# A change to a kernel

A Trainium2 kernel in raw Bass. Each change is traced through the code before it is run; then its result is given, and at the end why.

## The inputs

From the reference program:

~~~python
D_MODEL = 1024
BATCH = 1
SEQ = 256
DEPTH = 2
D_FF = 2816
CHUNK = 128
A_GROUPS = 4
A_GROUP_CH = 128
A_HALF = A_GROUPS * A_GROUP_CH
N_HEADS = 8
HEAD_DIM = 64
ATT_W = N_HEADS * HEAD_DIM
IDX_HEADS = 8
IDX_DIM = 64
TOPK_MAX = 256
Q_BLOCK = 128
ROPE_THETA = 10000.0
EPS = 1e-6
SPLIT_SIZES = (A_HALF, A_HALF, ATT_W, ATT_W, ATT_W, IDX_HEADS * IDX_DIM, IDX_DIM, IDX_HEADS, D_MODEL, D_MODEL)
SPLIT_POINTS = tuple(int(v) for v in np.cumsum(SPLIT_SIZES)[:-1])
N_IN = int(sum(SPLIT_SIZES))
N_HEADS_2 = 4
BRANCH_WIDTH = N_HEADS_2 * HEAD_DIM
N_BRANCHES = 4
RMS_EPS = 1e-6
DSW_PATTERNS = ((128, 1), (512, 4), (2048, 16))
MLA_Q_RANK = 192
MLA_KV_RANK = 128
MLA_NOPE_DIM = 64
MLA_ROPE_DIM = 32
MLA_V_DIM = 64
NSA_CMP_BLOCK = 32
NSA_CMP_STRIDE = 16
NSA_CMP_HIDDEN = 128
NSA_SEL_BLOCK = 64
NSA_TOP_N = 16
NSA_WINDOW = 512
NSA_KV_DIM = 64
NSA_FORCE_SCORE = 1e9
N_ALIBI_HEADS = 8
D_IN = sum(w for _, w in IN_SPLITS)
_drawn_inputs = setup_inputs
def setup_inputs(seed=0):
    out = dict(first_inputs(seed))
    for name, value in second_inputs(seed + 1).items():
        if name != "x":
            out[name + "_2"] = value
    return out
def setup_inputs(seed=0):
    import zlib
    import numpy as np
    out = dict(_drawn_inputs(seed))
    spreads = {}
    factors = {'b_gate': 7.769,
     'gmlp_ln_g': 4.687,
     'gmlp_ln_b': 8.0,
     'mla_q_norm_2': 8.0,
     'mla_kv_norm_2': 7.045,
     'nsa_pos_2': 4.08,
     'nsa_b1_2': 8.0,
     'nsa_b2_2': 8.0,
     'b_merge_2': 8.0}
    for name, (base, spread) in spreads.items():
        noise = np.random.default_rng([zlib.crc32(name.encode()), seed]).standard_normal(out[name].shape)
        drawn = base * np.exp(spread * noise) if base else spread * noise
        out[name] = __import__('jax').numpy.asarray(drawn.astype(out[name].dtype))
    for name, factor in factors.items():
        out[name] = (out[name] * factor).astype(out[name].dtype)
    return out
~~~

## The kernel

This version passes the check below. Parts that the changes do not touch are left out, as marked.

~~~python
from contextlib import ExitStack
import numpy as np
import concourse.bass as bass
from concourse import mybir
ALU = mybir.AluOpType
ACT = mybir.ActivationFunctionType
AX = mybir.AxisListType
F32 = mybir.dt.float32
F16 = mybir.dt.float16
BF16 = mybir.dt.bfloat16
P = 128
D = 1024
T = 256
TT = T // P
DEPTH = 2
DK = D // P
FF = 2816
FK = FF // P
# ... lines 19 to 21 left out
PACK = 384
HD = 64
# ... lines 24 to 27 left out
SLOTS = 6
SLOT = 2048
HALF = 1024
STAGES = ("F0", "A0", "F1", "F2", "A1", "F3", "B0", "B1")
# ... lines 32 to 34 left out
FFNS = ("F0", "F1", "F2", "F3")
MIX_A = ("A0", "A1")
MIX_B = ("B0", "B1")
# ... lines 38 to 44 stand in the diff
    out = []
    for s in STAGES:
# ... lines 47 to 50 left out
        elif s in MIX_A:
# ... lines 52 to 61 left out
        elif s in MIX_B:
# ... lines 63 to 83 left out
    place, size, split, last = {}, [], [], []
    first = [("F0", "gate", 0), ("F0", "up", 0), ("F0", "gate", 1), ("F0", "up", 1)]
    for b, key in enumerate(first):
        place[key] = [(k // 4, k % 4 * 4 * P + b * P) for k in range(DK)]
    size, split, last = [SLOT, SLOT], [True, True], [(first[3], True), (first[3], False)]
    used = SLOT
    stage = "F0"
    for key, kt, width, kind, end in weight_pieces():
        if key in first:
# ... lines 93 to 107 left out
PLACE, SIZE, SPLIT, LAST = lay_chunks()
# ... lines 109 to 119 left out
        elif s in MIX_A:
# ... lines 121 to 124 left out
        elif s in MIX_B:
# ... lines 126 to 161 left out
def span(t):
    return slice(0, T) if t == 2 else slice(t * P, t * P + P)
# ... lines 164 to 167 left out
def after(s):
    return STAGES[STAGES.index(s) + 1]
def sections(widths):
    at, out = 0, {}
    for name, w in widths:
        out[name] = (at, at + w)
# ... lines 174 to 183 stand in the diff
class Signal:
# ... lines 185 to 190 left out
    def by(self, key):
        assert self.keys[self.n] == key, (self.sem.name, self.keys[self.n], key)
        self.n += 1
        return self.sem
    def at(self, key):
        return self.sem, self.count[key]
# ... lines 197 to 199 left out
    def link(self, ins):
        ins.then_inc(self.sem, 1)
        self.n += 1
        self.eng.wait_ge(self.sem, self.n)
def build(nc, x_in, w_in, par_in, gm_in, grow_in, const_in, out):
    ctx = ExitStack()
    with ctx:
        def sb(name, shape, dtype=F32):
            return ctx.enter_context(nc.sbuf_tensor(name, shape, dtype))
        def signal(name, keys):
            return Signal(nc, ctx, name, keys)
        ring = sb("ring", [P, SLOTS, SLOT])
        w_high = ring[:, :, :].bitcast(BF16).rearrange("p s (n two) -> p s n two", two=2)[:, :, :, 1]
        w_low = sb("w_low", [P, SLOTS, SLOT], F16)
        xT = sb("xT", [P, DK, T])
        hP = sb("hP", [P, DK, 2, T], F16)
        con = sb("con", [P, NCONST])
        par = sb("par", [P, NPAR])
        gm = sb("gm", [P, NGM])
        both_gains = sb("both_gains", [P, DK])
# ... lines 220 to 222 left out
        ones = sb("ones", [P, P])
        eps = sb("eps", [P, 2])
        sq = sb("sq", [P, 2, T])
        acc = sb("acc", [P, T])
        rcol = sb("rcol", [P, 2, TT])
        WORK = 21200
        work = sb("work", [P, WORK])
        ps = ctx.enter_context(nc.psum_tensor("ps", [P, 8, 512], F32))
        def area(at, *shape):
            n = int(np.prod(shape))
            assert at + n <= WORK, (at, n)
            v = work[:, at:at + n]
            if len(shape) == 2:
                v = v.rearrange("p (a b) -> p a b", a=shape[0])
            if len(shape) == 3:
                v = v.rearrange("p (a b c) -> p a b c", a=shape[0], b=shape[1])
            return v, at + n
# ... lines 240 to 242 left out
        def const(name, h=None):
            a, b = CONST[name]
            v = con[:, a:b]
            return v if h is None else v.rearrange("p (h n) -> p h n", h=h)
        def param(name):
            a, b = PAR[name]
            return par[:, a:b]
        def gmlp(name):
            a, b = GM[name]
# ... lines 252 to 257 stand in the diff
        sums, e = area(e, TT, 4)
        shared = e
# ... lines 260 to 272 left out
        tanh_g, e = area(e, 2 * DK, T)
# ... lines 274 to 280 stand in the diff
        d_qkT, e = area(e, 4, T)
# ... lines 282 to 307 left out
        rope_b2, _ = area(e, 4, T)
# ... lines 309 to 313 left out
        out_r, _ = area(e, TT)
        first_sq, _ = area(16384, DK, T)
        first_so_far = ps[:, 0, :].rearrange("p (n t) -> p n t", n=2)
        sq_n, e = area(16384, 2, T)
        acc_n, _ = area(e, T)
        x_landed = [ctx.enter_context(nc.semaphore(f"x_landed{i}")) for i in range(4)]
        par_landed = ctx.enter_context(nc.semaphore("par_landed"))
        ident_landed = ctx.enter_context(nc.semaphore("ident_landed"))
        con_landed = ctx.enter_context(nc.semaphore("con_landed"))
# ... lines 323 to 329 left out
        split = signal("split", [(c, h) for c in range(NCHUNK) for h in range(len(SPLITS[c]))])
        done = signal("done", tile_order())
        chunk_done = signal("chunk_done", [c for c in range(NCHUNK) if LAST[c][1]])
        x_done = signal("x_done", [k for s in STAGES[1:] for k in half_keys(s)])
        half_done = signal("half_done", [(s, n) for s in STAGES[:-1] for n in range(HEAD[after(s)], DK)])
        set_up = signal("set_up", ["memory"])
        halved = signal("halved", ["bias"])
        squared = signal("squared", [k + (i,) for s in norms[1:] for k in half_keys(s) for i in range(STREAMS[s])])
# ... lines 338 to 344 stand in the diff
        rooted = signal("rooted", by_half)
# ... lines 346 to 352 left out
        high = signal("high", [(s, k, t) for s in inner for t in norm_spans(s) for k in range(DK)])
# ... lines 354 to 361 left out
        gained = signal("gained", OUT_GROUPS)
# ... lines 363 to 368 stand in the diff
        mixers = [s for s in STAGES if s in MIX_A + MIX_B]
# ... lines 370 to 414 left out
        cmp_mixed = signal("cmp_mixed", MIX_B)
        stick_scores = signal("stick_scores", MIX_B)
# ... lines 417 to 422 stand in the diff
        stick_mixed = signal("stick_mixed", MIX_B)
        merge_tanh = signal("merge_tanh", [(s, br, n) for s in MIX_B for br in range(4) for n in range(DK)])
# ... lines 425 to 445 left out
        with nc.Block() as block:
            @block.sync
            def _(sp):
                def chunk(c):
                    if c >= SLOTS:
                        end, runs_on = LAST[c - SLOTS]
                        sp.wait_ge(*(chunk_done.at(c - SLOTS) if runs_on else done.at(end)))
                    a = HALF if c == 0 else 0
                    sp.dma_start(ring[:, c % SLOTS, a:SIZE[c]], w_in[:, START[c] + a:START[c + 1]]
                                 ).then_inc(slot_landed[c % SLOTS], 16)
                for i in range(2):
                    sp.dma_start(xT[:, 2 * i:2 * i + 2, :], x_in[:, 2 * i:2 * i + 2, :]).then_inc(x_landed[i], 16)
# ... lines 458 to 464 stand in the diff
                        sp.wait_ge(*done.at(("A0", "out", DK - 1)))
                        sp.dma_start(gm[:, :], gm_in[1]).then_inc(gm_landed, 16)
                    if c == PLACE["F3", "gate", 8][0][0]:
                        sp.wait_ge(*done.at(("A1", "out", DK - 1)))
                        sp.dma_start(gm[:, 0:D], grow_in).then_inc(gm_landed, 16)
# ... lines 470 to 475 left out
            def _(pool):
# ... lines 477 to 491 left out
            def _(pe):
                seen = set()
                def weights(c, a, b):
                    for h, (first, end) in enumerate(SPLITS[c]):
                        if first < b and a < end and (c, h) not in seen:
                            seen.add((c, h))
                            pe.wait_ge(*split.at((c, h)))
# ... lines 499 to 501 left out
                def step(bank, key, k, kt, rhs, m=P, ends=True):
                    c, a = PLACE[key][k]
                    weights(c, a, a + m)
                    slot = c % SLOTS
                    nc.tensor.matmul(bank, w_high[:, slot, a:a + m], rhs(k, 0), start=(k == 0), stop=False)
                    nc.tensor.matmul(bank, w_high[:, slot, a:a + m], rhs(k, 1), start=False, stop=False)
                    mm = nc.tensor.matmul(bank, w_low[:, slot, a:a + m], rhs(k, 0), start=False, stop=(k == kt - 1))
                    if ends and k == kt - 1:
                        mm.then_inc(done.by(key), 1)
                    elif ends and LAST[c] == (key, True) and PLACE[key][k + 1][0] != c:
                        mm.then_inc(chunk_done.by(c), 1)
                    return mm
                def tile(bank, key, kt, rhs, m=P):
                    for k in range(kt):
                        step(bank, key, k, kt, rhs, m)
# ... lines 517 to 528 left out
                    return nc.tensor.matmul(bank, column.to_broadcast([P, P]), const("ident"), start=True, stop=True)
# ... lines 530 to 536 left out
                def norm_spread(s, t):
                    pe.wait_ge(*inverted.at((s, t)))
                    over_rows(ps[:, ROOT_BANK[t], 0:P], rcol[:, 1, t:t + 1]).then_inc(spread.by((s, t)), 1)
                def first_tiles(s, keys):
                    for t in norm_spans(s):
                        for k in range(DK):
                            pe.wait_ge(*low.at((s, k, t)))
                            for b, key in enumerate(keys):
                                step(ps[:, b, span(t)], key, k, DK, lambda k, part: hP[:, k, part, span(t)], ends=(t > 0))
                            if t == 0 and k == 1:
                                norm_sums(s, 1)
                            if t == 0 and k == 4:
# ... lines 549 to 552 left out
                def first_norm(s):
                    idle_work(WARM[0])
# ... lines 555 to 567 stand in the diff
                    pe.wait_ge(*inverted.at((s, 2)))
# ... lines 569 to 572 left out
                def last_tiles(s, kind, kt, rhs, sums_at, spread_at):
# ... lines 574 to 579 left out
                    for n in range(HEAD[nxt], DK):
                        pe.wait_ge(*x_done.at(half_of(nxt, LATE_BANK[n], 0)))
                        for k in range(kt):
                            step(ps[:, LATE_BANK[n], 0:P], (s, kind, n), k, kt, lambda k, part: rhs(k, part)[:, P:T])
                            i += 1
                            if i == sums_at:
# ... lines 586 to 610 stand in the diff
                        for n in range(4):
                            step(ps[:, n, 0:T], (s, "out", n), k, DK, lambda k, part: z[:, k, part, :])
                    last_tiles(s, "out", DK, lambda k, part: z[:, k, part, :], 9, 20)
                def product_tok(s, z):
                    def steps(g, k):
# ... lines 616 to 618 left out
                        slot, at_rest = c % SLOTS, (lambda part: z[:, k, part, span(t)])
# ... lines 620 to 651 left out
                            mm = nc.tensor.transpose(ps[:, 4 + h, a:a + P], probs[:, h, a:a + P], const("ident"))
# ... lines 653 to 740 left out
                def mixer_b(s):
# ... lines 742 to 820 left out
                        tile(ps[:, b, 0:T], (s, "merge", br, n), DK, h_part)
# ... lines 822 to 900 left out
                    for h in range(4):
                        q, k = head(d_qkT, 0, h), head(d_qkT, 2, h)
                        nc.tensor.matmul(ps[:, 4 + h, 0:T], k[:, 0:P], q, start=True, stop=True)
                        mm = nc.tensor.matmul(ps[:, 4 + h, T:PACK], k[:, P:T], q[:, P:T], start=True, stop=True)
# ... lines 905 to 916 stand in the diff
                    mix_values(lambda t, h: d_v[:, t, h * HD:h * HD + HD]).then_inc(stick_mixed.by(s), 1)
# ... lines 918 to 942 left out
            def _(act):
# ... lines 944 to 958 left out
                def root(s, t):
                    act.wait_ge(*stat_done.at((s, t)))
                    sums_x = ps[:, ROOT_BANK[t], P:P + 1]
                    if s == "B0":
                        act.wait_ge(*offset.at((s, t)))
                        nc.scalar.activation(rcol[:, 0, t:t + 1], ps[:, ROOT_BANK[t], P + 1:P + 2], ACT.Sqrt, scale=1.0 / D,
                                             bias=small_eps[:, t:t + 1])
# ... lines 966 to 970 left out
                def high_part(s, k, t):
                    act.wait_ge(*normed.at((s, k, t)))
                    nc.scalar.activation(hP[:, k, 0, span(t)], ps[:, RAW_BANK[k % 2], wide_as(t)], ACT.Copy
                                         ).then_inc(high.by((s, k, t)), 1)
                def first_norm(s):
                    for i in (0, 2, 1):
                        act.wait_ge(x_landed[i], 16)
# ... lines 978 to 987 stand in the diff
                    nc.scalar.preload_act_table(ACT.Sqrt)
# ... lines 989 to 993 left out
# ... lines 994 to 1007 stand in the diff
# ... lines 1008 to 1012 left out
# ... lines 1013 to 1024 stand in the diff
                    act.wait_ge(*shifts_ready.at((s, u)))
                    for h in range(4):
                        for t, (a, b) in enumerate(HALVES):
                            ins = nc.scalar.activation(ps[:, 4 + h, a:b], ps[:, 4 + h, a:b], ACT.Exp,
                                                       scale=scale, bias=negmax[:, t, h:h + 1], accum_out=sums[:, t, h:h + 1])
# ... lines 1030 to 1110 left out
                def mixer_b(s):
# ... lines 1112 to 1169 left out
                    def merge(br, n):
                        p = DK * br + n
                        b = PAIR_B[p]
                        act.wait_ge(*done.at((s, "merge", br, n)))
                        if p < 4:
                            act.wait_ge(*taken(s, GATES_B[4 + p]))
                        elif p < 28:
                            act.wait_ge(*merged.at((s, (p - 4) // DK, (p - 4) % DK)))
                        else:
                            act.wait_ge(*z_raw.at((s, n - 4)))
                        at = DEPTH * 2 * DK + 4 * DK * l + p
                        nc.scalar.activation(sig2[:, p % 4, :], ps[:, b, 0:T], ACT.Tanh, scale=0.5, bias=half_bias[:, at:at + 1]
                                             ).then_inc(merge_tanh.by((s, br, n)), 1)
# ... lines 1183 to 1225 left out
                    nc.scalar.activation(cmp_pT[0:NCMP, :, :].rearrange("p (b h) t -> p b (h t)", b=2), ps[0:NCMP, 6:8, :],
                                         ACT.Copy).then_inc(cmp_copied.by(s), 1)
# ... lines 1228 to 1230 left out
                    act.wait_ge(*stick_z.at(s))
# ... lines 1232 to 1237 stand in the diff
                    merge(2, 1), merge(2, 2)
# ... lines 1239 to 1253 left out
                def last_norm():
                    nc.scalar.preload_act_table(ACT.Sqrt)
                    for t in range(TT):
# ... lines 1257 to 1263 left out
                        nc.scalar.activation(out_root[:, t:t + 1], out_sq[:, t, i:i + 1], ACT.Sqrt, scale=1.0 / D,
                                             bias=out_rest[:, t:t + 1]).then_inc(out_rooted.by(t), 1)
                        act.wait_ge(*out_inverted.at(t))
                        act.wait_ge(*gained.at(groups[-1]))
                        nc.scalar.activation(outs[:, t, 512:D], outs[:, t, 512:D], ACT.Copy, scale=out_r[:, t:t + 1]
# ... lines 1269 to 1278 stand in the diff
                    if s == "F0":
# ... lines 1280 to 1289 left out
            def _(dve):
                chain = Chain(nc, ctx, dve, "dve_chain")
                def add_square(s, n, t):
                    for i in range(STREAMS[s]):
# ... lines 1294 to 1300 left out
                        if n < DK - 1:
                            ins = nc.vector.tensor_tensor(a[:, span(t)] if n == DK - 2 else so_far, q[:, n % 2, span(t)], so_far, ALU.add)
                        else:
                            ins = nc.vector.tensor_tensor(a[:, span(t)], last_square(s, t, i), a[:, span(t)], ALU.add)
                        ins.then_inc(summed.by((s, n, t, i)), 1)
                def invert(s, t):
                    if s == "B0":
                        dve.wait_ge(*stat_done.at((s, t)))
                        nc.vector.tensor_scalar(small_eps[:, t:t + 1], ps[:, ROOT_BANK[t], P:P + 1], EPS / D, EPS * EPS,
                                                ALU.mult, ALU.add).then_inc(offset.by((s, t)), 1)
                    dve.wait_ge(*rooted.at((s, t)))
# ... lines 1312 to 1318 stand in the diff
                    elif t == 1:
                        dve.wait_ge(*low.at((s, k + 6, 0)))
                    nc.vector.scalar_tensor_tensor(ps[:, RAW_BANK[k % 2], wide_as(t)], x, g, r, ALU.mult, ALU.mult
                                                   ).then_inc(normed.by((s, k, t)), 1)
                def low_part(s, k, t):
                    dve.wait_ge(*high.at((s, k, t)))
                    nc.vector.tensor_tensor(hP[:, k, 1, span(t)], ps[:, RAW_BANK[k % 2], wide_as(t)], hP[:, k, 0, span(t)], ALU.subtract
                                            ).then_inc(low.by((s, k, t)), 1)
                def row_tiles(s, t):
                    scaled(s, 0, t)
                    for k in range(1, DK):
                        scaled(s, k, t)
                        low_part(s, k - 1, t)
# ... lines 1332 to 1349 stand in the diff
                                            ).then_inc(halved.by("bias"), 1)
                def update(s, kind, n, t, scale):
                    if t == 0:
                        dve.wait_ge(*half_done.at((s, n)))
                    else:
# ... lines 1355 to 1365 stand in the diff
                                                ).then_inc(hid_raw.by((s, j)), 1)
# ... lines 1367 to 1393 left out
                def updates_out(s, scale):
# ... lines 1395 to 1405 left out
                    add_square(nxt, 4, 1)
# ... lines 1407 to 1425 stand in the diff
                        low_part(nxt, k - 1, 0)
                    low_part(nxt, DK - 1, 0)
                    row_tiles(nxt, 1)
                def rotate(s, t, rows, bank, cos, sin, product):
                    dve.wait_ge(*swapped.at((s,) + t))
                    nc.vector.tensor_tensor(product, ps[rows, bank, 0:T], cos, ALU.mult).then_inc(cos_done.by((s,) + t), 1)
# ... lines 1432 to 1444 left out
                def normalise(s, u, gate=None):
# ... lines 1446 to 1452 left out
                    for t, (a, b) in enumerate(HALVES):
                        r = sums[:, t, :].rearrange("p (h o) -> p h o", o=1).to_broadcast([P, 4, b - a])
                        ins = nc.vector.tensor_tensor(probs[:, :, a:b], ps[:, 4:8, a:b], r, ALU.mult)
                    ins.then_inc(probs_ready.by((s, u)), 1)
                def mixer_a(s):
# ... lines 1458 to 1473 left out
                    def top_rounds(count, first=False):
                        for i in range(count):
                            for t, (a, b) in enumerate(HALVES):
                                if first and i == 0:
                                    dve.wait_ge(*scored.at((s, 7, t)))
                                ins = nc.vector.max(top8[:, 8 * t:8 * t + 8], score[:, a:b])
                            chain.link(ins)
                            for t, (a, b) in enumerate(HALVES):
                                ins = nc.vector.match_replace(score[:, a:b], top8[:, 8 * t:8 * t + 8], score[:, a:b], TAKEN)
                            chain.link(ins)
# ... lines 1484 to 1502 left out
                    for p in range(4):
                        head_score(2 * p), head_score(2 * p + 1)
# ... lines 1505 to 1515 stand in the diff
# ... lines 1516 to 1559 left out
                def mixer_b(s):
# ... lines 1561 to 1604 left out
                    def merge(br, n):
                        p = DK * br + n
                        b = PAIR_B[p] + 1
                        dve.wait_ge(*done.at((s, "prod", br, n)))
                        dve.wait_ge(*merge_tanh.at((s, br, n)))
                        ins = nc.vector.scalar_tensor_tensor(ps[:, b, 0:T] if br else z2[:, n, :], sig2[:, p % 4, :], 1.0,
                                                             ps[:, b, 0:T], ALU.add, ALU.mult)
                        if br == 0:
                            ins.then_inc(merged.by((s, br, n)), 1)
                            return
                        chain.link(ins)
                        dve.wait_ge(*merged.at((s, min(br, 3) - 1, n)))
                        ins = nc.vector.tensor_tensor(z2[:, n, :] if br < 3 else ps[:, b, 0:T], z2[:, n, :], ps[:, b, 0:T], ALU.add)
                        if br < 3:
                            ins.then_inc(merged.by((s, br, n)), 1)
                        else:
                            ins.then_inc(z_raw.by((s, n)), 1)
# ... lines 1622 to 1704 left out
                    for odd in range(2):
                        ins = nc.vector.scalar_tensor_tensor(
# ... lines 1707 to 1727 left out
                    chain.link(nc.vector.scalar_tensor_tensor(probs, ps[:, 4:8, 0:PACK], scale, before, ALU.mult, ALU.add))
# ... lines 1729 to 1737 stand in the diff
                    merge(2, 0), merge(2, 1), merge(2, 2)
# ... lines 1739 to 1786 left out
def rope_tables(half, apart):
# ... lines 1788 to 1792 left out
    c, s = np.cos(ang).T, np.sin(ang).T
# ... lines 1794 to 1806 stand in the diff
    t, s = np.arange(T)[:, None], np.arange(T)[None, :]
# ... lines 1808 to 1828 left out
def vec(v):
    return v.reshape(-1, P).T
def rows(v):
    return np.broadcast_to(v.reshape(1, -1), (P, v.size))
# ... lines 1833 to 1836 left out
        gu, down = a[name + "_w_gu"][l], a[name + "_w_down"][l]
        for j in range(FK):
            c = slice(P * j, P * j + P)
            out[s, "gate", j], out[s, "up", j] = tiles(gu[:, :FF][:, c]), tiles(gu[:, FF:][:, c])
        for n in range(DK):
            out[s, "down", n] = tiles(down[:, P * n:P * n + P])
    s, w, at = MIX_A[l], a["w_in"][l], 0
    for kind, n, each in (("u", 4, P), ("va", 2, BW), ("q", 4, P), ("k", 4, P), ("v", 2, BW), ("qi", 4, P), ("ki", 1, HD),
                          ("wi", 1, 8), ("ga", DK, P), ("gb", DK, P)):
# ... lines 1846 to 1850 left out
    for kind, m in (("pa", a["w_pa"][l]), ("pb", a["w_pb"][l]), ("out", a["w_out"][l])):
# ... lines 1852 to 1858 left out
    w, at, cols = a["w_in_2"][l], 0, {}
# ... lines 1860 to 1862 left out
        cols[name] = w[:, at:at + n]
# ... lines 1864 to 1866 left out
    def put(kind, n, *parts):
        out[s, kind, n] = tiles(np.concatenate(parts, axis=1))
    for kind in ("aq", "ak", "ag", "qc", "cg", "bg", "dq", "dk", "dg"):
# ... lines 1870 to 1893 left out
def lay_out_weights(a):
# ... lines 1895 to 1899 left out
    for key, kt, width, _, _ in weight_pieces():
        m = pieces.pop(key)
        assert m.shape == (P, kt * width), (key, m.shape)
        for k, (c, at) in enumerate(PLACE[key]):
            w[:, START[c] + at:START[c] + at + width] = m[:, k * width:(k + 1) * width]
# ... lines 1905 to 1915 stand in the diff
    par = np.concatenate(cols, axis=1)
    assert par.shape[1] == NPAR
    gm = np.stack([np.concatenate([rows(a["gmlp_ln_g"][l]), rows(a["gmlp_ln_b"][l]), rows(a["gmlp_b_s"][l]),
                                   a["gmlp_w_s"][l].transpose(2, 0, 1).reshape(P, -1)], axis=1) for l in range(DEPTH)])
    return par, gm
def kernel(**inputs):
    import concourse.bacc as bacc
    from concourse.bass_utils import run_bass_kernel_spmd
# ... lines 1924 to 1930 stand in the diff
    out = nc.dram_tensor("out_0", [P, TT, D], F32, kind="ExternalOutput").ap()
# ... lines 1932 to 1935 left out
~~~

## The check

Each version is built for the chip and then run in the instruction-level simulator with its race detector on. The run must end, and the outputs must be finite and agree with the reference within bounds. A version can fail by a data race, a semaphore race, a deadlock, NaN or inf, wrong values, a read of memory that it has not written, or a refusal by the build. The simulator fills memory that was never written with NaN and refuses most reads of bytes that still belong to an earlier tile.

## Change 1, to the kernel above

~~~diff
--- before.py
+++ after.py
@@ -38,7 +38,7 @@
 HEAD = {s: DK if s == "F0" else 6 if PREV[s] in FFNS else 4 for s in STAGES}
 STREAMS = {s: 2 if s == "B0" else 1 for s in STAGES}
 RAW_BANK = (5, 7)
-WARM = (32, 4, 8)
+WARM = (38, 5, 12)
 ROOT_BANK = (6, 4)
 LATE_BANK = {4: 1, 5: 2, 6: 3, 7: 4}
 def weight_pieces():
@@ -174,10 +174,10 @@
         at += w
     return out, at
 CONST, NCONST = sections([
-    ("ident", P), ("cos64", T), ("sin64", T), ("cos32", T), ("sin32", T),
+    ("ident", P), ("g_F0", DK), ("cos64", T), ("sin64", T), ("cos32", T), ("sin32", T),
     ("causal", PACK), ("alibi_a", 4 * PACK), ("alibi_c", 4 * PACK), ("alibi_cmp", 4 * TT * NCMP),
     ("one_or_two", PACK), ("upto", P), ("before", PACK), ("later", P)])
-PAR, NPAR = sections([("g_" + s, DK) for s in STAGES + ("N1",)]
+PAR, NPAR = sections([("g_" + s, DK) for s in STAGES[1:] + ("N1",)]
                      + [("b_gate", DEPTH * 2 * DK), ("b_merge", DEPTH * 4 * DK), ("g_q", DEPTH * 2), ("g_kv", DEPTH),
                         ("b1", DEPTH * 2), ("b2_k", DEPTH), ("pos", DEPTH * 32), ("b2_v", DEPTH * HD)])
 GM, NGM = sections([("ln_g", 512), ("ln_b", 512), ("b_s", 512), ("w_s", 512)])
@@ -252,6 +252,7 @@
             return gm[:, a:b]
         hidden, e = pairs(0, FK)
         sig, e = area(e, 4, T)
+        rest, _ = area(e, 2, 2, T)
         probs, e = area(0, 4, PACK)
         probsT, e = area(e, 4, PACK)
         negmax, e = area(e, TT, 4)
@@ -274,7 +275,7 @@
         gated, e = area(e, 2, T)
         b_qT, e = area(shared, 4, T)
         b_kT, e = area(e, 4, T)
-        stick_log, _ = area(shared, 4, PACK)
+        stick_log = work[:, shared:shared + 4 * PACK].bitcast(F16).rearrange("p (h s m) -> p h s m", h=4, s=2)
         a_qkT, e = area(e, 4, T)
         c_qkT, e = area(e, 4, T)
         zP, _ = pairs(e - 8 * T, DK)
@@ -338,7 +339,7 @@
         summed = signal("summed", [k + (i,) for s in norms[1:] for k in half_keys(s) if k[1] > 0 for i in range(STREAMS[s])])
         first_squared = signal("first_squared", (0, 2, 1))
         first_by_dve = signal("first_by_dve", (3,))
-        first_summed = signal("first_summed", (2, 1))
+        first_summed = signal("first_summed", (0, 2, 1))
         by_half = [(s, t) for s in norms for t in norm_spans(s)]
         stat_done = signal("stat_done", by_half)
         offset = signal("offset", [("B0", t) for t in range(TT)])
@@ -363,6 +364,8 @@
         out_by_dve = signal("out_by_dve", range(TT))
         out_by_act = signal("out_by_act", range(TT))
         silu_done = signal("silu_done", [(s, j) for s in FFNS for j in range(FK)])
+        rest_out = signal("rest_out", [(s, j, i) for s in FFNS for j in range(2, FK) for i in range(2)])
+        rest_in = signal("rest_in", [(s, j, i) for s in FFNS for j in range(2, FK) for i in range(2)])
         hid_raw = signal("hid_raw", [(s, j) for s in FFNS for j in range(FK)])
         hid_high = signal("hid_high", [(s, j) for s in FFNS for j in range(FK)])
         hid_low = signal("hid_low", [(s, j) for s in FFNS for j in range(FK)])
@@ -417,6 +420,8 @@
         stick_z = signal("stick_z", MIX_B)
         stick_ln = signal("stick_ln", MIX_B)
         stick_sp = signal("stick_sp", MIX_B)
+        stick_high = signal("stick_high", MIX_B)
+        stick_low = signal("stick_low", MIX_B)
         stick_sums = signal("stick_sums", MIX_B)
         stick_exponent = signal("stick_exponent", MIX_B)
         stick_probs = signal("stick_probs", MIX_B)
@@ -458,7 +463,7 @@
                 sp.dma_start(ring[:, 0, 0:HALF], w_in[:, 0:HALF]).then_inc(first_landed, 16)
                 for c in range(NCHUNK):
                     if c == 3:
-                        sp.dma_start(con[:, P:NCONST], const_in[:, P:NCONST]).then_inc(con_landed, 16)
+                        sp.dma_start(con[:, P + DK:NCONST], const_in[:, P + DK:NCONST]).then_inc(con_landed, 16)
                     if c == SLOTS:
                         sp.dma_start(gm[:, :], gm_in[0]).then_inc(gm_landed, 16)
                     if c == PLACE["F2", "gate", 8][0][0]:
@@ -555,13 +560,11 @@
                     pe.wait_ge(*first_by_dve.at(3))
                     for i in range(2):
                         for t in range(TT):
-                            nc.tensor.matmul(ps[:, ROOT_BANK[t], T:T + 1], first_sq[:, 6 + i, span(t)], ones[:, 0:1],
+                            nc.tensor.matmul(ps[:, 4 + 2 * t, T:T + 1], first_sq[:, 6 + i, span(t)], ones[:, 0:1],
                                              start=(i == 0), stop=False)
                     pe.wait_ge(*first_summed.at(1))
-                    for i in range(2):
-                        for t in range(TT):
-                            mm = nc.tensor.matmul(ps[:, ROOT_BANK[t], T:T + 1], first_sq[:, i, span(t)], ones[:, 0:1],
-                                                  start=False, stop=(i == 1))
+                    for t in range(TT):
+                        mm = nc.tensor.matmul(ps[:, 4 + 2 * t, T:T + 1], acc[:, span(t)], ones[:, 0:1], start=False, stop=True)
                     mm.then_inc(stat_done.by((s, 2)), 1)
                     idle_work(WARM[1])
                     pe.wait_ge(ident_landed, 16)
@@ -586,25 +589,37 @@
                                 norm_sums(nxt, 0)
                             if i == spread_at:
                                 norm_spread(nxt, 0)
+                def step_both(b, key, k, kt, both):
+                    c, a = PLACE[key][k]
+                    weights(c, a, a + P)
+                    slot = c % SLOTS
+                    nc.tensor.matmul(ps[:, b, :], w_high[:, slot, a:a + P], both.rearrange("p s t -> p (s t)"), start=(k == 0), stop=False)
+                    mm = nc.tensor.matmul(ps[:, b, 0:T], w_low[:, slot, a:a + P], both[:, 0, :], start=False, stop=(k == kt - 1))
+                    if k == kt - 1:
+                        mm.then_inc(done.by(key), 1)
+                    elif PLACE[key][k + 1][0] != c and LAST[c] == (key, True):
+                        mm.then_inc(chunk_done.by(c), 1)
                 def ffn(s):
                     first_tiles(s, [(s, "gate", 0), (s, "up", 0), (s, "gate", 1), (s, "up", 1)])
                     for j in range(2, FK):
                         b = 2 * (j % 4)
                         if j >= 4:
                             pe.wait_ge(*silu_done.at((s, j - 4)))
-                        tile(ps[:, b, 0:T], (s, "gate", j), DK, h_part)
+                        for k in range(DK):
+                            step_both(b, (s, "gate", j), k, DK, hP[:, k, :, :])
                         if j >= 4:
                             pe.wait_ge(*hid_low.at((s, j - 4)))
-                        tile(ps[:, b + 1, 0:T], (s, "up", j), DK, h_part)
+                        for k in range(DK):
+                            step_both(b + 1, (s, "up", j), k, DK, hP[:, k, :, :])
                     for n in range(HEAD[after(s)]):
                         if n < 4:
                             pe.wait_ge(*hid_low.at((s, FK - 2 + n // 2)))
                         for k in range(FK):
                             if n == 0:
                                 pe.wait_ge(*hid_low.at((s, k)))
-                            step(ps[:, n, 0:T], (s, "down", n), k, FK, lambda k, part: hidden[:, k, part, :])
+                            step_both(n, (s, "down", n), k, FK, hidden[:, k, :, :])
                     last_tiles(s, "down", FK, lambda k, part: hidden[:, k, part, :],
-                               *((13, 24) if after(s) == "B0" else (10, 22)))
+                               *((23, 33) if after(s) == "B0" else (13, 25)))
                 def product_out(s, z):
                     for k in range(DK):
                         pe.wait_ge(*z_low.at((s, k)))
@@ -905,12 +920,16 @@
                     mm.then_inc(stick_scores.by(s), 1)
                     for n in range(2, 8):
                         merge(1, n)
-                    pe.wait_ge(*stick_sp.at(s))
+                    pe.wait_ge(*stick_low.at(s))
+                    later, all_ones = const("later").bitcast(BF16)[:, 1::2], ones[:, :].bitcast(BF16)[:, 1::2]
                     for h in range(4):
-                        sp_h = stick_log[:, h, :]
-                        nc.tensor.matmul(ps[:, 4 + h, T:PACK], const("later"), sp_h[:, T:PACK], start=True, stop=True)
-                        nc.tensor.matmul(ps[:, 4 + h, 0:T], const("later"), sp_h[:, 0:T], start=True, stop=False)
-                        mm = nc.tensor.matmul(ps[:, 4 + h, P:T], ones[:, :], sp_h[:, T:PACK], start=False, stop=True)
+                        high, low_ = stick_log[:, h, 0, :], stick_log[:, h, 1, :]
+                        nc.tensor.matmul(ps[:, 4 + h, T:PACK], later, high[:, T:PACK], start=True, stop=False)
+                        nc.tensor.matmul(ps[:, 4 + h, T:PACK], later, low_[:, T:PACK], start=False, stop=True)
+                        nc.tensor.matmul(ps[:, 4 + h, 0:T], later, high[:, 0:T], start=True, stop=False)
+                        nc.tensor.matmul(ps[:, 4 + h, 0:T], later, low_[:, 0:T], start=False, stop=False)
+                        nc.tensor.matmul(ps[:, 4 + h, P:T], all_ones, high[:, T:PACK], start=False, stop=False)
+                        mm = nc.tensor.matmul(ps[:, 4 + h, P:T], all_ones, low_[:, T:PACK], start=False, stop=True)
                     mm.then_inc(stick_sums.by(s), 1)
                     merge(2, 0), merge(2, 1), merge(2, 2)
                     pe.wait_ge(*stick_probs.at(s))
@@ -978,10 +997,8 @@
                         nc.scalar.activation(first_sq[:, 2 * i:2 * i + 2, :] if i else first_so_far, xT[:, 2 * i:2 * i + 2, :],
                                              ACT.Square).then_inc(first_squared.by(i), 1)
                     act.wait_ge(*stat_done.at((s, 2)))
-                    for t in range(TT):
-                        ins = nc.scalar.activation(rcol[:, 0, t:t + 1], ps[:, ROOT_BANK[t], T:T + 1], ACT.Sqrt, scale=1.0 / D,
-                                                   bias=eps[:, 0:1])
-                    ins.then_inc(rooted.by((s, 2)), 1)
+                    nc.scalar.activation(rcol[:, 0, :].rearrange("p (t o) -> p t o", o=1), ps[:, 4:7:2, T:T + 1], ACT.Sqrt, scale=1.0 / D,
+                                         bias=eps[:, 0:1]).then_inc(rooted.by((s, 2)), 1)
                     for k in range(DK):
                         high_part(s, k, 2)
                 def norm(s):
@@ -994,14 +1011,13 @@
                     if HEAD[s] == 4:
                         square(s, 4, 1)
                         square(s, 5, 1)
-                        high_part(s, 0, 0)
+                        high_part(s, 0, 0), high_part(s, 1, 0)
                         square(s, 6, 1)
-                        high_part(s, 1, 0), high_part(s, 2, 0)
+                        high_part(s, 2, 0), high_part(s, 3, 0)
                         square(s, 7, 1)
-                        high_part(s, 3, 0)
+                        high_part(s, 4, 0)
                         root(s, 1)
-                        high_part(s, 4, 0), high_part(s, 5, 0)
-                        high_part(s, 6, 0), high_part(s, 7, 0)
+                        high_part(s, 5, 0), high_part(s, 6, 0), high_part(s, 7, 0)
                     else:
                         high_part(s, 0, 0)
                         square(s, 6, 1)
@@ -1013,12 +1029,24 @@
                     for k in range(DK):
                         high_part(s, k, 1)
                 def ffn(s):
+                    def copy_rest(j, i):
+                        act.wait_ge(*done.at((s, ("gate", "up")[i], j)))
+                        if j >= 4:
+                            act.wait_ge(*rest_in.at((s, j - 2, i)))
+                        nc.scalar.activation(rest[:, j % 2, i, :], ps[:, 2 * (j % 4) + i, T:2 * T], ACT.Copy
+                                             ).then_inc(rest_out.by((s, j, i)), 1)
                     for j in range(FK):
                         b = 2 * (j % 4)
-                        act.wait_ge(*done.at((s, "gate", j)))
+                        if j < 2:
+                            act.wait_ge(*done.at((s, "gate", j)))
+                        else:
+                            copy_rest(j, 0)
+                            act.wait_ge(*rest_in.at((s, j, 0)))
                         if j >= 4:
                             act.wait_ge(*hid_raw.at((s, j - 4)))
                         nc.scalar.activation(sig[:, j % 4, :], ps[:, b, 0:T], ACT.Silu).then_inc(silu_done.by((s, j)), 1)
+                        if j >= 2:
+                            copy_rest(j, 1)
                         act.wait_ge(*hid_raw.at((s, j)))
                         nc.scalar.activation(hidden[:, j, 0, :], ps[:, b + 1, 0:T], ACT.Copy).then_inc(hid_high.by((s, j)), 1)
                 def exps(s, u, scale=1.0):
@@ -1232,6 +1260,9 @@
                     own.link(nc.scalar.activation(ps[:, 4:8, 0:PACK], ps[:, 4:8, 0:PACK], ACT.Exp, scale=-1.0))
                     nc.scalar.activation(ps[:, 4:8, 0:PACK], ps[:, 4:8, 0:PACK], ACT.Ln, bias=1.0).then_inc(stick_ln.by(s), 1)
                     for p in range(11, 17):
+                        if p == 14:
+                            act.wait_ge(*stick_sp.at(s))
+                            nc.scalar.activation(stick_log[:, :, 0, :], ps[:, 4:8, 0:PACK], ACT.Copy).then_inc(stick_high.by(s), 1)
                         merge(p // DK, p % DK)
                     act.wait_ge(*stick_exponent.at(s))
                     nc.scalar.activation(probsT, ps[:, 4:8, 0:PACK], ACT.Exp).then_inc(stick_probs.by(s), 1)
@@ -1269,10 +1300,10 @@
                                              ).then_inc(out_by_act.by(t), 1)
                         act.wait_ge(*out_by_act.at(t))
                         act.dma_start(out[:, t, 512:D], outs[:, t, 512:D]).then_inc(written, 16)
+                act.dma_start(con[:, 0:P + DK], const_in[:, 0:P + DK]).then_inc(ident_landed, 16)
                 for i in range(2, 4):
                     act.dma_start(xT[:, 2 * i:2 * i + 2, :], x_in[:, 2 * i:2 * i + 2, :]).then_inc(x_landed[i], 16)
                 act.dma_start(par[:, :], par_in).then_inc(par_landed, 16)
-                act.dma_start(con[:, 0:P], const_in[:, 0:P]).then_inc(ident_landed, 16)
                 nc.scalar.preload_act_table(ACT.Sqrt)
                 act.wait_ge(*set_up.at("memory"))
                 for s in STAGES:
@@ -1312,7 +1343,7 @@
                     nc.vector.reciprocal(rcol[:, 1, t:t + 1], rcol[:, 0, t:t + 1]).then_inc(inverted.by((s, t)), 1)
                 def scaled(s, k, t):
                     dve.wait_ge(*spread.at((s, t)))
-                    g = (both_gains if s == "B0" else param("g_" + s))[:, k:k + 1]
+                    g = (both_gains if s == "B0" else const("g_F0") if s == "F0" else param("g_" + s))[:, k:k + 1]
                     x, r = xT[:, k, span(t)], ps[:, ROOT_BANK[t % 2], wide_as(t)]
                     if k >= 2:
                         dve.wait_ge(*low.at((s, k - 2, t)))
@@ -1332,18 +1363,22 @@
                     low_part(s, DK - 1, t)
                 def first_norm(s):
                     dve.wait_ge(*first_squared.at(2))
-                    nc.vector.tensor_tensor(first_so_far, first_sq[:, 4:6, :], first_so_far, ALU.add).then_inc(first_summed.by(2), 1)
+                    nc.vector.tensor_tensor(first_sq[:, 4, :], first_sq[:, 4, :], ps[:, 0, 0:T], ALU.add).then_inc(first_summed.by(0), 1)
+                    dve.wait_ge(*first_summed.at(0))
+                    chain.link(nc.vector.tensor_tensor(ps[:, 0, 0:T], first_sq[:, 5, :], ps[:, 0, T:2 * T], ALU.add))
+                    nc.vector.tensor_tensor(ps[:, 0, 0:T], first_sq[:, 4, :], ps[:, 0, 0:T], ALU.add).then_inc(first_summed.by(2), 1)
                     dve.wait_ge(x_landed[3], 16)
                     nc.vector.tensor_tensor(first_sq[:, 6:8, :], xT[:, 6:8, :], xT[:, 6:8, :], ALU.mult
                                             ).then_inc(first_by_dve.by(3), 1)
                     dve.wait_ge(*first_squared.at(1))
                     dve.wait_ge(*first_summed.at(2))
-                    nc.vector.tensor_tensor(first_sq[:, 0:2, :], first_sq[:, 2:4, :], first_so_far, ALU.add
-                                            ).then_inc(first_summed.by(1), 1)
+                    chain.link(nc.vector.tensor_tensor(ps[:, 0, 0:T], first_sq[:, 2, :], ps[:, 0, 0:T], ALU.add))
+                    nc.vector.tensor_tensor(acc[:, :], first_sq[:, 3, :], ps[:, 0, 0:T], ALU.add).then_inc(first_summed.by(1), 1)
                     dve.wait_ge(*rooted.at((s, 2)))
                     nc.vector.reciprocal(rcol[:, 1, :], rcol[:, 0, :]).then_inc(inverted.by((s, 2)), 1)
+                    dve.wait_ge(ident_landed, 16)
+                    row_tiles(s, 2)
                     dve.wait_ge(par_landed, 16)
-                    row_tiles(s, 2)
                     nc.vector.tensor_tensor(both_gains[:, :], param("g_N1"), param("g_B0"), ALU.mult)
                     a = PAR["b_gate"][0]
                     nc.vector.tensor_scalar(half_bias[:, :], par[:, a:a + DEPTH * 6 * DK], 0.5, None, ALU.mult
@@ -1355,11 +1390,19 @@
                         dve.wait_ge(*done.at((s, kind, n)))
                     b = LATE_BANK[n] if t == 1 else n
                     y = ps[:, b, 0:T] if t == 2 else ps[:, b, 0:P]
+                    if kind == "down" and t == 2:
+                        chain.link(nc.vector.scalar_tensor_tensor(xT[:, n, :], ps[:, b, T:2 * T], scale, xT[:, n, :], ALU.mult, ALU.add))
                     nc.vector.scalar_tensor_tensor(xT[:, n, span(t)], y, scale, xT[:, n, span(t)], ALU.mult, ALU.add
                                                    ).then_inc(x_done.by((after(s), n, t)), 1)
                 def ffn(s):
                     for j in range(FK):
                         b = 2 * (j % 4) + 1
+                        if j >= 2:
+                            for i in range(2):
+                                dve.wait_ge(*rest_out.at((s, j, i)))
+                                both = ps[:, b - 1 + i, 0:T]
+                                nc.vector.tensor_tensor(both, rest[:, j % 2, i, :], both, ALU.add).then_inc(rest_in.by((s, j, i)), 1)
+                            dve.wait_ge(*rest_in.at((s, j, 1)))
                         dve.wait_ge(*done.at((s, "up", j)))
                         dve.wait_ge(*silu_done.at((s, j)))
                         nc.vector.tensor_tensor(ps[:, b, 0:T], sig[:, j % 4, :], ps[:, b, 0:T], ALU.mult
@@ -1407,19 +1450,20 @@
                     invert(nxt, 0)
                     update(s, "out", 5, 1, scale)
                     add_square(nxt, 5, 1)
-                    scaled(nxt, 0, 0)
+                    scaled(nxt, 0, 0), scaled(nxt, 1, 0)
+                    low_part(nxt, 0, 0)
                     update(s, "out", 6, 1, scale)
+                    scaled(nxt, 2, 0)
+                    low_part(nxt, 1, 0)
                     add_square(nxt, 6, 1)
-                    for k in range(1, 3):
-                        scaled(nxt, k, 0)
-                        low_part(nxt, k - 1, 0)
-                    update(s, "out", 7, 1, scale)
                     scaled(nxt, 3, 0)
                     low_part(nxt, 2, 0)
+                    update(s, "out", 7, 1, scale)
+                    scaled(nxt, 4, 0)
+                    low_part(nxt, 3, 0)
                     add_square(nxt, 7, 1)
-                    for k in range(4, 6):
-                        scaled(nxt, k, 0)
-                        low_part(nxt, k - 1, 0)
+                    scaled(nxt, 5, 0)
+                    low_part(nxt, 4, 0)
                     invert(nxt, 1)
                     for k in range(6, DK):
                         scaled(nxt, k, 0)
@@ -1505,11 +1549,11 @@
                         rope(*ROPED_A[6 + p])
                     top_rounds(2, first=True)
                     rope("k", 1)
-                    top_rounds(2)
+                    top_rounds(1)
                     rope("k", 2)
-                    top_rounds(2)
+                    top_rounds(1)
                     rope("k", 3)
-                    top_rounds(2)
+                    top_rounds(4)
                     chain.link(nc.vector.scalar_tensor_tensor(keyset, score, 0.5 * TAKEN, const("one_or_two"), ALU.is_le, ALU.subtract))
                     shifts_a(0)
                     normalise(s, 0)
@@ -1729,9 +1773,13 @@
                     nc.vector.scalar_tensor_tensor(ps[:, 4:8, 0:PACK], probs, -1.0, probs, ALU.mult, ALU.max).then_inc(stick_z.by(s), 1)
                     merge(1, 2), merge(1, 3), merge(1, 4)
                     dve.wait_ge(*stick_ln.at(s))
-                    nc.vector.scalar_tensor_tensor(stick_log, probs, 0.0, ps[:, 4:8, 0:PACK], ALU.max, ALU.add
+                    nc.vector.scalar_tensor_tensor(ps[:, 4:8, 0:PACK], probs, 0.0, ps[:, 4:8, 0:PACK], ALU.max, ALU.add
                                                    ).then_inc(stick_sp.by(s), 1)
-                    merge(1, 5), merge(1, 6), merge(1, 7)
+                    merge(1, 5)
+                    dve.wait_ge(*stick_high.at(s))
+                    nc.vector.tensor_tensor(stick_log[:, :, 1, :], ps[:, 4:8, 0:PACK], stick_log[:, :, 0, :], ALU.subtract
+                                            ).then_inc(stick_low.by(s), 1)
+                    merge(1, 6), merge(1, 7)
                     dve.wait_ge(*stick_sums.at(s))
                     nc.vector.tensor_tensor(ps[:, 4:8, 0:PACK], probs, ps[:, 4:8, 0:PACK], ALU.subtract
                                             ).then_inc(stick_exponent.by(s), 1)
@@ -1794,13 +1842,14 @@
     cos, sin = np.ones((2 * apart, T)), np.zeros((2 * apart, T))
     cos[:half], cos[apart:apart + half], sin[:half], sin[apart:apart + half] = c, c, -s, s
     return np.tile(cos, (P // (2 * apart), 1)), np.tile(sin, (P // (2 * apart), 1))
-def constants():
+def constants(first_gain):
     c = np.zeros((P, NCONST), np.float32)
     def put(name, v):
         a, b = CONST[name]
         v = np.asarray(v, np.float32)
         c[:v.shape[0], a:b] = v.reshape(v.shape[0], -1)
     put("ident", np.eye(P))
+    put("g_F0", vec(first_gain))
     for half, name in ((32, "64"), (16, "32")):
         cos, sin = rope_tables(half, 32)
         put("cos" + name, cos), put("sin" + name, sin)
@@ -1905,11 +1954,11 @@
     assert not pieces, pieces.keys()
     return w
 def lay_out_params(a):
-    gains = {"F0": a["ffn1_norm"][0], "A0": a["mix_norm"][0], "F1": a["ffn2_norm"][0], "F2": a["ffn1_norm"][1],
+    gains = {"A0": a["mix_norm"][0], "F1": a["ffn2_norm"][0], "F2": a["ffn1_norm"][1],
              "A1": a["mix_norm"][1], "F3": a["ffn2_norm"][1], "N1": a["final_norm"], "B0": a["norm_g_2"][0],
              "B1": a["norm_g_2"][1]}
     pad = np.zeros((DEPTH, 64), np.float32)
-    cols = [vec(gains[s]) for s in STAGES + ("N1",)]
+    cols = [vec(gains[s]) for s in STAGES[1:] + ("N1",)]
     cols += [vec(a["b_gate"]), vec(a["b_merge_2"]), vec(np.concatenate([a["mla_q_norm_2"], pad], axis=1)),
              vec(a["mla_kv_norm_2"]), vec(a["nsa_b1_2"]), vec(np.tile(a["nsa_b2_2"][:, 0], (1, 2))),
              a["nsa_pos_2"].transpose(1, 3, 0, 2).reshape(P, -1), rows(a["nsa_b2_2"][:, 1])]
@@ -1924,7 +1973,7 @@
     a = {name: np.asarray(v) for name, v in inputs.items()}
     par, gm = lay_out_params(a)
     arrays = {"x": np.ascontiguousarray(a["x"][0].T.reshape(DK, P, T).transpose(1, 0, 2)), "w": lay_out_weights(a),
-              "par": par, "gm": gm, "grow": rows(a["final_norm_g_2"]), "const": constants()}
+              "par": par, "gm": gm, "grow": rows(a["final_norm_g_2"]), "const": constants(a["ffn1_norm"][0])}
     arrays = {f"in_{name}": np.ascontiguousarray(v) for name, v in arrays.items()}
     nc = bacc.Bacc("TRN2", target_bir_lowering=False, num_devices=1)
     aps = [nc.dram_tensor(n, v.shape, F32, kind="ExternalInput").ap() for n, v in arrays.items()]
~~~

### Trace

1. The hunks in order.
   - `WARM` counts change.
   - `g_F0` moves from `par` into `con` columns P to P+DK.
   - `rest` takes 1024 words of `work` after `sig`.
   - `stick_log` becomes an F16 high/low pair at `shared`.
   - New signals are `rest_out`, `rest_in`, `stick_high` and `stick_low`; `first_summed` gains key 0.
   - The two `con` DMAs are split at P+DK.
   - First-norm sums move to `ps[:, 4 + 2 * t, T]`, with `acc` as the last operand.
   - `step_both` writes whole banks in the FFNs, and the sum and spread points move.
   - The stick matmuls use bf16 views.
   - ACT: one two-column `Sqrt`, reordered `high_part` calls, `copy_rest`, a stick high copy, and the ident DMA first.
   - DVE: the first-norm sum is rewritten, two adds per FFN tile, an added update, reordered `updates_out`, moved `top_rounds`, and the stick split.
   - Host: layouts follow.

2. Gain move. `con[:, 0:P + DK]` covers ident and `g_F0`, and the sp DMA starts at P+DK, so the two neither overlap nor leave a gap. Does DVE read `const("g_F0")` before it lands? `dve.wait_ge(ident_landed, 16)` stands before `row_tiles(s, 2)`, and 16 is the full count of that one DMA. `par_landed` still precedes `both_gains` and `half_bias`. `PAR` and `cols` both use `STAGES[1:]`, so NPAR agrees, and `put("g_F0", vec(first_gain))` fills [128, 8].

3. First-norm sum. ACT leaves squares 0 and 1 in bank 0 at 0:T and T:2T, and 4, 5 in `first_sq`. `first_squared.at(2)` is count 2, so both are complete.
   - DVE forms sq4 += ps[0:T], then waits `first_summed.at(0)`, which closes the WAR on ps[0:T].
   - Next ps[0:T] = sq5 + ps[T:2T], linked; then ps[0:T] += sq4 gives 0+1+4+5, count 2.
   - `first_summed.at(2)` is waited, sq2 is added with a link, and `acc` = sq3 + ps, count 3. PE waits `at(1)`, which is 3.

   The `by` order 0, 2, 1 matches the keys. Each instruction has at most one PSUM tensor input. PE adds blocks 6 and 7 separately, so all eight blocks enter once.

4. Do the statistics reach the right columns? PE puts t=0 in bank 4 and t=1 in bank 6. `ps[:, 4:7:2, T:T+1]` selects 4 then 6, into `rcol[:, 0, 0:2]`. Each bank has its own starting matmul and its group stays open only there. The idle bank is on left-out lines; both banks were already the statistic banks, and the printed section has no idle call between the sums.

5. `step_both`. `hP[:, k, :, :]` is [128, 2, 256] and flattens to 512 columns, one bank of 2 KiB. The first matmul puts high×high in 0:T and high×low in T:2T; the second adds low×high to 0:T. With k=0 the start clears the bank once and the second matmul finds the bits set. The total of the halves equals the old three products. The T:2T half gets no `stop` of its own, but the bank's last matmul, over 0:T, carries one; the Trainium skill's PSUM page says that setting the last flag has no observable effect on hardware. `chunk_done` keeps its condition and place.

6. `rest` handshake, j=2. ACT waits gate done, copies bank 4 T:2T to `rest[:, 0, 0]`, increments `rest_out`, then waits `rest_in` (2,0). DVE adds it into bank 4 0:T. ACT runs Silu, waits up done, and copies bank 5. DVE adds, waits its own `rest_in` (2,1), waits `silu_done`, and multiplies. ACT takes the high part after `hid_raw`. No cycle: DVE needs `rest_out` (j,1), which ACT issues after Silu and before its `hid_raw` wait.
   - j=4 reuses slot 0 and waits `rest_in` (2,i), so the old reads are complete.
   - j=6 reuses banks 4 and 5: gate waits `silu_done` (2), which follows the DVE add, itself after ACT's copy; up waits `hid_low` (2).
   - j=21 uses banks 2, 3 and slot 1.

   Signal counts are 2 per j, in the same order on both sides. j=0 and 1 come from `first_tiles`, whose three matmuls need no fold.

7. Does `rest` overwrite live mixer data? Its first write at j=2 follows gate 2 on PE, after `first_tiles`, which waits every `low` of a norm depending on the previous stage's output. The mixer's PE reads precede that. The extent is 5632 + 1024 + 1024 = 7680 words, below 16384 where `first_sq` begins.

8. Down tiles. n=0,1 wait `hid_low` (20), whose banks are 0 and 1; n=2,3 wait (21); n=4,5 use banks of j=18, covered by the k loop at n=0. `update` folds T:2T into `xT` with a link, then 0:T; `x_done` rides the second. That path runs only for `down` with t=2; late tiles use the three-matmul `step` and need no fold.

9. Sum and spread points. The late half has 2×22 = 44 steps, so 23 and 33, or 13 and 25, all occur. At 23 the bank-4 wait for n=7 concerns a head tile and does not depend on the new norm, so moving the sums later creates no cycle.

10. `updates_out` against ACT. DVE: scaled 0, 1, low 0, update 6, scaled 2, low 1, square-add 6, scaled 3, low 2, update 7, scaled 4, low 3, square-add 7, scaled 5, low 4, invert. ACT: high 0, 1, square 6, high 2, 3, square 7, high 4, root, high 5 to 7. low 1 needs high 1, before square 6. low 2 follows square 6, whose update is earlier. low 3 needs high 3, before square 7; low 4 follows square 7, with normed 4 ready. `scaled` k always follows low k-2. PE reaches `norm_sums(s, 1)` after low 1. Every wait has an earlier producer.

11. Stick. The new view is 4×2×384 halves in the same 1536 words. DVE writes softplus in place in banks 4 to 7 (`stick_sp`); ACT copies high before p=14; DVE, after merge(1,5), subtracts into low. Could merge(1,5) starve? Its tanh is p=13, issued before ACT's `stick_sp` wait, and `stick_sp` needs only merges to (1,4). DVE merges (1,6) and (1,7) follow `stick_high`. PE's guards inside its merge are left out; its calls through (1,7) are issued before the `stick_low` wait. PE then overwrites the banks after both readers, since `stick_low` follows `stick_high`. Odd bf16 halves of 0/1 masks and ones are exact, and the mix of bf16 stationary with F16 moving is that of `w_high`. The 0:T start comes after T:PACK finished, so clearing the bits harms nothing.

12. `top_rounds`: 2+1+1+4 = 8, as 2+2+2+2 was; only the ropes sit earlier.

13. Nothing found breaks ordering, banks or arithmetic. The riskiest access is DVE's fold into a gate bank that ACT has just read; it closes with `dve.wait_ge(*rest_out.at((s, j, i)))` and ACT's `rest_in` wait. Residual risk lies in left-out lines and the strided slices. The forecast is a pass.

Verdict before the run: it passes the check (chance of passing: 84 in 100).

### Result

The version failed with a data race.

~~~text
PsumBankConflict: PSUM bank conflict (core 0): PE WRITE(ps) and the earlier DVE READ(ps) both use PSUM bank 3, partitions 0-31, and nothing orders them: the earlier instruction is DVE instruction #355 and engine PE is only synchronized with DVE instructions through #354.
Prior Instruction I-19743 : DVE TensorScalarPtr wait:S[done]>=118 out=[dt.float32@xT_set+1664:[[2048, 128], [1, 128]]] in=[dt.float32@ps_set+1536:[[4096, 128], [1, 128]], 0.5, dt.float32@xT_set+1664:[[2048, 128], [1, 128]]] op0=AluOpType.mult reverse0=False op1=AluOpType.add reverse1=False apply_transpose=False is_tensor_scalar_addr=False is_scalar_tensor_tensor=True is_tensor_tensor_scan=False negate_second_output=False  update:S[x_done]++1
Current Instruction I-5069 :  PE Matmult wait:S[split]>=130 out=[dt.float32@ps_set+1536:[[4096, 128], [1, 128]]] in=[dt.float16@hP_set:[[4096, 128], [1, 128]], dt.bfloat16@ring_set+14337:[[24576, 128], [2, 128]]] start_tensor_calc=True stop_tensor_calc=False tile_size=(128, 128) tile_position=(0, 0) 
~~~

## Trying a fix

The prior instruction is DVE #355, the late update: `xT` offset 1664 is 6·256 + 128, so n=6, t=1, and `ps` offset 1536 is bank 3, `LATE_BANK[6]`. The current instruction is PE's opening matmul of the fourth tile in `first_tiles`, at k=0, t=0, with `hP` offset 0. Before it PE waits only for `low.at((s, 0, 0))`. Change 1 moved `low_part(nxt, 0, 0)` in `updates_out` ahead of `update(s, "out", 6, 1, scale)`, so that signal is DVE #354 and does not cover the read in #355. With PE's waits as they stand, a repair must put the n=6 read before low 0. Restoring that order in `updates_out` suffices and adds no PE wait for stages with another head. Updates 4 and 5 already precede low 0, and bank 4 still belongs to the later sums.

~~~diff
--- before.py
+++ after.py
@@ -1452,6 +1452,6 @@
                     add_square(nxt, 5, 1)
                     scaled(nxt, 0, 0), scaled(nxt, 1, 0)
+                    update(s, "out", 6, 1, scale)
                     low_part(nxt, 0, 0)
-                    update(s, "out", 6, 1, scale)
                     scaled(nxt, 2, 0)
                     low_part(nxt, 1, 0)
~~~

The count that releases PE into bank 3 now comes after update 6 on DVE. Update 6 waits for a late tile that needs no new `low`, so no cycle forms. ACT can still run high 0, high 1 and square 6, and `scaled(nxt, 2, 0)` still follows low 0. Signal orders and space stay the same. The remaining risk is a fault this one hid in the later stages, above all the stick split and left-out bank guards. Chance of passing: 80 in 100.

The patched version failed with a data race.

~~~text
PsumBankConflict: PSUM bank conflict (core 0): DVE READ(ps) and the earlier PE WRITE(ps) both use PSUM bank 0, partitions 0-31, and nothing orders them: the earlier instruction is PE instruction #3024 and engine DVE is only synchronized with PE instructions through #2997. Two engines may not access one 2048-byte PSUM bank within the same 32-partition quadrant at the same time, reads included and whether or not their bytes overlap (here partitions 0-127 on PE and 0-127 on DVE): the bank is one single-ported RAM per partition and the hardware does not arbitrate. On trn2 the NEFF runs to completion and NRT reports TRAINIUM_NC_ERROR_TYPE_PSUM_COLLISION (NRT_EXEC_COMPLETED_WITH_ERR, code 1004), a colliding read can return corrupted data and a colliding Activation or DVE write is mostly dropped; measured for every pairing of a PE write, an Activation read or write and a DVE read or write in one block, clean across quadrants and across banks. Order the two with a semaphore wait, or put them on different banks. (neuron-cc's scheduler fences such pairs, in a pass concourse does not run; Tile 
~~~

### A second try, on top of the first

The first fault is gone; a second stands behind the same moved line, so the first patch fell short. The message is cut before its operands. PE #3024 is 27 past #2997: 24 matmuls of late tile 7 and three of bank 0's first step, if #2997 ends late tile 6. DVE has then done `update(s, "out", 6, 1, scale)` but not update 7. Between them stands `add_square(nxt, 6, 1)`, which for n = `DK - 2` reads `so_far`. Its definition is left out; it is likely in bank 0, as `first_so_far` is. Change 1 put low 0, and low 1, ahead of it, so `low.at((s, 0, 0))` again released PE too early. The repair places update 6 and its square-add before low 0. For n=7 only `a` and the last square are added.

~~~diff
--- before.py
+++ after.py
@@ -1453,8 +1453,8 @@
                     scaled(nxt, 0, 0), scaled(nxt, 1, 0)
                     update(s, "out", 6, 1, scale)
+                    add_square(nxt, 6, 1)
                     low_part(nxt, 0, 0)
                     scaled(nxt, 2, 0)
                     low_part(nxt, 1, 0)
-                    add_square(nxt, 6, 1)
                     scaled(nxt, 3, 0)
                     low_part(nxt, 2, 0)
~~~

PE enters banks 0 to 3 only after DVE's last reads of bank 3 and of the running sum. No cycle appears: ACT reaches square 6 after high 0 and high 1, whose inputs `scaled(nxt, 0, 0)` and `scaled(nxt, 1, 0)` precede update 6. Low 0 still precedes scaled 2, and each signal keeps its key order. The place of `so_far` is inferred, and later stages, the stick split among them, have not yet been shown to run. Chance of passing: 82 in 100.

The patched version passed the check.

The second failure and the pass bear out that, with PE's waits as they stand, low 0 must follow `add_square(nxt, 6, 1)`; no chip ran it. That `so_far` lies in bank 0 remains a guess at left-out lines. The patch cures both races, giving up low 0 and low 1 before that square-add. The first cause errs twice: "suffices" is refuted by the second run, and "waits only" omits the `pe.wait_ge(*split.at((c, h)))` in `weights`. The printed code shows no further place.

## Why change 1 failed

The rule, from the messages and the code: a wait covers the DVE instructions up to the one that increments, and none after it. The `low` wait for k=0 guards more than `hP`. Apart from the `split` waits for its weights, it is the one printed wait in `first_tiles` before PE opens all four banks, so every DVE read of those banks that no earlier wait of PE covers must stand ahead of that increment.

Before the change the two reads that it left uncovered were protected in this way. `update(s, "out", 6, 1, scale)` and `add_square(nxt, 6, 1)` both preceded the first `low_part` of `updates_out`. Moving the update back cured the first race and left the second: the running sum `so_far`, likely in bank 0, was still read after low 0. With no further wait on PE, both reads have to precede it.

A chip has no order either. A late read could take the new matmul's data, and the Trainium skill's PSUM page says that a TensorE write and a VectorE read in one bank and quadrant at once collide with an error. How often the timing allows it is not known.

The trace in hindsight. Step 10 left out the test that mattered. It listed "scaled 0, 1, low 0, update 6" in the right order, with "square-add 6" further on, then closed with "Every wait has an earlier producer". That tests for deadlock. It never asked what else PE had relied on `low` 0 to order.

The printed code showed the first hazard: `first_tiles` steps into `ps[:, b, span(t)]` for all four keys, while `update` with t=1 reads `ps[:, b, 0:P]` with `b = LATE_BANK[n]`. For the second it gave a warning: `add_square` reads `so_far`, whose definition is left out, and the diff moved that call behind two `low_part` calls. The patched version puts both back ahead of the first.

Step 13's "Nothing found breaks ordering, banks or arithmetic" therefore fails. Its riskiest access, the fold into the gate bank, is ordered as traced. The counts in steps 6, 8 and 9 hold: `rest` slots by j % 2, banks 4 and 5 for j=18, and 44 late steps.

To carry over. When a change moves a signalling instruction earlier on its engine, list every earlier read or write that a consumer's wait on it had been covering and no other wait covers, including those of running sums and of PSUM banks that the consumer is about to access. Proving that each wait has a producer does not test this.
